# A change to a kernel

A Trainium2 kernel in raw Bass. Each change is traced through the code before it is run; then its result is given, and at the end why.

## The inputs

From the reference program:

~~~python
D_MODEL = 1024
BATCH = 1
SEQ = 512
DEPTH = 1
DEC_BATCH = 8
DEC_SEQ = 1
PAST_LEN = 4096
PAGE_SIZE = 128
S5_GROUP = 16
S5_GROUPS = D_MODEL // 32
S5_WIDTH = S5_GROUPS * S5_GROUP
S5_STATE = 64
S5_DT_MIN = 0.001
S5_DT_MAX = 0.1
M2_INNER = D_MODEL
M2_HEADDIM = 64
M2_HEADS = M2_INNER // M2_HEADDIM
M2_GROUPS = 4
M2_HPG = M2_HEADS // M2_GROUPS
M2_STATE = 128
M2_CONV = 4
M2_CHUNK = 128
M2_CONV_DIM = M2_INNER + 2 * M2_GROUPS * M2_STATE
M2_DT_MIN = 0.001
M2_DT_MAX = 0.1
PEER_HEADS = 8
PEER_NKEYS = 128
PEER_TOPK = 16
PEER_DKEY = 256
PEER_DHALF = PEER_DKEY // 2
PEER_EXPERTS = PEER_NKEYS * PEER_NKEYS
PEER_BLOCK = 128
IN_DIM = S5_WIDTH + M2_INNER + M2_CONV_DIM + M2_HEADS + 2 * D_MODEL
NORM_EPS = 1e-6
GNORM_EPS = 1e-5
kernel_name = "hybrid_s5_ssd_peer_decode_step"
~~~

The reference program's inputs, by name, type and shape:

~~~text
x_prompt: float32 [1, 512, 1024]
x_sample: float32 [8, 1, 1024]
state_s5_re: float32 [1, 8, 32, 64]
state_s5_im: float32 [1, 8, 32, 64]
state_ssm: float32 [1, 8, 16, 64, 128]
state_conv: float32 [1, 8, 3, 2048]
c_prompt: float32 [1, 1024]
c_sample: float32 [8, 1024]
w_ada: float32 [1, 1024, 6144]
b_ada: float32 [1, 6144]
g_norm1: float32 [1, 1024]
g_norm2: float32 [1, 1024]
w_in: float32 [1, 1024, 5648]
s5_a_re: float32 [1, 32, 64]
s5_a_im: float32 [1, 32, 64]
s5_log_dt: float32 [1, 32]
s5_b_re: float32 [1, 32, 64, 16]
s5_b_im: float32 [1, 32, 64, 16]
s5_c_re: float32 [1, 32, 16, 64]
s5_c_im: float32 [1, 32, 16, 64]
s5_d: float32 [1, 32, 16]
s5_w_glu: float32 [1, 512, 512]
s5_b_glu: float32 [1, 512]
w_branch_a: float32 [1, 512, 1024]
conv_w: float32 [1, 4, 2048]
conv_b: float32 [1, 2048]
dt_bias: float32 [1, 16]
a_log: float32 [1, 16]
d_skip: float32 [1, 16]
g_ssm_norm: float32 [1, 1024]
w_branch_b: float32 [1, 1024, 1024]
w_out: float32 [1, 1024, 1024]
w_query: float32 [1, 1024, 2048]
sub_keys: float32 [1, 8, 2, 128, 128]
expert_down: float32 [1, 16384, 1024]
expert_up: float32 [1, 16384, 1024]
g_final: float32 [1024]
w_ada_final: float32 [1024, 2048]
b_ada_final: float32 [2048]
~~~

## The kernel

This version passes the check below. Parts that the changes do not touch are left out, as marked.

~~~python
import math
from contextlib import ExitStack
import numpy as np
import concourse.bass as bass
from concourse import mybir
F32 = mybir.dt.float32
U32 = mybir.dt.uint32
I32 = mybir.dt.int32
ALU = mybir.AluOpType
ACT = mybir.ActivationFunctionType
AX_X = mybir.AxisListType.X
P = 128
# ... lines 13 to 20 left out
NC_ROWS = NS + 1
NMOD = 8
# ... lines 23 to 35 left out
NGR = 4
HPG = 4
PH = 8
NK = 128
TOPK = 16
DQ = PH * 256
NEG = -3.0e38
class Link:
    def __init__(self, eng, sem):
        self.eng, self.sem, self.n = eng, sem, 0
    def __call__(self, ins):
        self.n += 1
        ins.then_inc(self.sem, 1)
        self.eng.wait_ge(self.sem, self.n)
class Arena:
    def __init__(self, tensor):
        self.t = tensor
    def halves(self, at, n=HW, apart=5 * KD * HW):
        return self.t[0:P, at:at + 2 * apart].rearrange("p (a b) -> p a b", b=apart)[:, :, 0:n]
    def __call__(self, at, *shape, rows=P):
        n = int(np.prod(shape))
        v = self.t[0:rows, at:at + n]
        if len(shape) == 2:
            return v.rearrange("p (a b) -> p a b", b=shape[1])
        if len(shape) == 3:
            return v.rearrange("p (a b c) -> p a b c", b=shape[1], c=shape[2])
        return v
class Map:
    W = 53000
    IDENT = 0
    ONES = 128
    GB = 256
    ZS = GB + KD * HW
    MG = ZS + KD * HW
    CV = MG + KD * HW
    OTHER = 5 * KD * HW
    HT = GB + 2 * OTHER
    LOCAL = HT + KD * T
    S5_RING = LOCAL
    SSD_RING = LOCAL + 2 * KD * 512 + 2 * 16 * 256 + 4 * T + 1024
    KEEP = LOCAL
    SCR = KEEP + 2144
    KT = SCR + 4608
    RING = KT + 2 * PH * NK
    H2T = RING + 2 * KD * 256
    QT = H2T + KD * HW
    SC = QT + 2 * HW
    ROWS = SC + 2 * 2 * PH * NK
    Z = ROWS + 4 * D
    SMALL = Z + 4 * 8 * 32
C_U, C_Z, C_X, C_DT, C_G = 0, S5W, S5W + D, S5W + D + CD, S5W + D + CD + NH
def w_in_columns(A, c0, n=512):
    return A["w_in"][0].rearrange("(k p) n -> p k n", p=P)[:, :, c0:c0 + n]
def two(ps_tile):
    return ps_tile[:, :, 0:HW]
def span(h):
    return slice(h * HA, h * HA + HW)
class Kept:
    def __init__(self, mem):
        M = Map.KEEP
        def take(*shape, rows=P):
            nonlocal M
            M += int(np.prod(shape))
            return mem(M - int(np.prod(shape)), *shape, rows=rows)
        self.st = take(NH, HD)
        self.cs = take(L, rows=NH)
        self.tm = take(2 * NB, NH)
        self.ex = take(KD, 17)
        self.vT = take(88)
        self.mask = take(P)
        self.xs_s = take(KD, NS)
        self.ys_s = take(KD, NS)
        assert M <= Map.SCR
def constants(nc, mem, sem):
    ident, ones = mem(Map.IDENT, P), mem(Map.ONES, P)
    s_const = sem("s_const")
    with nc.Block() as block:
        @block.gpsimd
        def _(pool):
            link = Link(pool, s_const)
# ... lines 116 to 122 stand in the diff
    bias = mem(M, 4, 512); M += 4 * 512
    mod = mem(M, 4, 512); M += 4 * 512
    x = mem(Map.GB + Map.OTHER, 5, D)
    c = mem(M, D, rows=NC_ROWS); M += D
    sc = mem(M, D, rows=NC_ROWS); M += D
    cT = mem(M, KD, 32); M += KD * 32
    stat = mem(M, 5); M += 8
    rstd = mem(M, 5); M += 8
    assert M <= Map.W
    g1 = mem(Map.GB, D)
    shift = mem(Map.GB + D, 2, D)
    scale = mem(Map.GB + 3 * D, 2, D)
    hT = mem(Map.HT, KD, T)
    ident = mem(Map.IDENT, P)
    s_c, s_bias, s_x, s_g = sem("cd_c"), sem("cd_bias"), sem("cd_x"), sem("cd_g")
# ... lines 138 to 144 stand in the diff
    s_dve = sem("cd_dve")
    hparts = [(b, half) for b in range(5) for half in range(2)]
    def rows_of(b):
        return P if b < NB else NS
    def strip(j, rows=NC_ROWS):
        return slice(32 * j, 32 * j + rows)
    with nc.Block() as block:
        @block.sync
        def _(sp):
            sp.dma_start(c[0:NS, :], A["c_sample"]).then_inc(s_c, 16)
            sp.dma_start(c[NS:NC_ROWS, :], A["c_prompt"]).then_inc(s_c, 16)
            wa = A["w_ada"][0].rearrange("(k p) n -> p k n", p=P)
            wf = A["w_ada_final"].rearrange("(k p) n -> p k n", p=P)
            def load_w(n):
                i, q = n // 4, n % 4
                src = wa[:, 2 * q:2 * q + 2, 2048 * i:2048 * i + 2048] if i < 3 else wf[:, 2 * q:2 * q + 2, :]
                if i:
                    sp.wait_ge(s_piece, n - 3)
                sp.dma_start(ring[q], src).then_inc(s_w[q], 16)
            load_w(0)
            load_w(1)
            sp.dma_start(x[:, 0:NB, :], A["x_prompt"][0].rearrange("(b p) d -> p b d", p=P)).then_inc(s_x, 16)
            sp.dma_start(x[0:NS, NB, :], A["x_sample"].rearrange("b s d -> (b s) d")).then_inc(s_x, 16)
            load_w(2)
            load_w(3)
            sp.dma_start(g1, A["g_norm1"][0:1, :].partition_broadcast(P)).then_inc(s_g, 16)
            for n in range(4, 16):
                load_w(n)
            sp.wait_ge(s_piece, 16)
            sp.dma_start(mem(Map.S5_RING, KD, 512), w_in_columns(A, C_U)).then_inc(s_first, 16)
        @block.scalar
        def _(act):
            ba = A["b_ada"].rearrange("a (i j n) -> a i j n", j=4, n=512)
            bf = A["b_ada_final"].rearrange("(a j n) -> a j n", a=1, n=512)
            for j in range(4):
                act.dma_start(bias[strip(j), 0:3, :], ba[:, :, j, :].partition_broadcast(NC_ROWS)).then_inc(s_bias, 16)
                act.dma_start(bias[strip(j), 3, :], bf[:, j, :].partition_broadcast(NC_ROWS)).then_inc(s_bias, 16)
            act.wait_ge(s_c, 32)
            nc.scalar.activation(sc, c, ACT.Silu).then_inc(s_silu, 1)
            act.wait_ge(s_x, 32)
            act.wait_ge(s_zero, 2)
            junk = mem(Map.HT, D)
            for b in range(5):
                n = rows_of(b)
                nc.scalar.activation(junk[0:n, :], x[0:n, b, :], ACT.Square,
                                     accum_out=stat[0:n, b:b + 1]).then_inc(s_sq, 1)
                act.wait_ge(s_sq, b + 1)
            act.wait_ge(s_var, 1)
            nc.scalar.activation(rstd, stat, ACT.Sqrt).then_inc(s_rstd, 1)
            def store_mod(i):
                for j in range(4):
                    act.wait_ge(s_mod, 4 * i + j + 1)
                    act.dma_start(mod_d[:, 2048 * i + 512 * j:2048 * i + 512 * j + 512],
                                  mod[strip(j), i, :]).then_inc(s_modw, 16)
            store_mod(0)
            act.wait_ge(s_modw, 64)
# ... lines 201 to 215 stand in the diff
            for k in range(KD):
                last = nc.tensor.transpose(ps[:, 4, k * 16:k * 16 + NC_ROWS], sc[:, k * P:(k + 1) * P],
                                           ident[0:NC_ROWS, 0:NC_ROWS])
            last.then_inc(s_cps, 1)
            pe.wait_ge(s_cT, 1)
            def batch(i):
                for q in range(4):
                    pe.wait_ge(s_w[q], 16 * (i + 1))
                    for k in (2 * q, 2 * q + 1):
                        for j in range(4):
                            last = nc.tensor.matmul(ps[strip(j, 32), i, :], cT[:, k, :],
                                                    ring[q][:, k % 2, 512 * j:512 * j + 512],
                                                    start=(k == 0), stop=(k == KD - 1))
                    last.then_inc(s_piece, 1)
            def turn(n):
                b, half = hparts[n]
                pe.wait_ge(s_h, b + 1)
                if n >= 4:
                    pe.wait_ge(s_hT, n - 3)
                m = rows_of(b)
                for k in range(4):
                    kk = 4 * half + k
# ... lines 238 to 247 stand in the diff
            nc.vector.memset(stat, 1.0).then_inc(s_zero, 1)
            nc.vector.memset(cT, 0.0).then_inc(s_zero, 1)
            dve.wait_ge(s_zero, 2)
            dve.wait_ge(s_cps, 1)
            nc.vector.tensor_copy(cT[:, :, 0:NC_ROWS], ps[:, 4, 0:KD * 16].rearrange("p (k c) -> p k c", c=16)[:, :, 0:NC_ROWS])\
                .then_inc(s_cT, 1)
            dve.wait_ge(s_sq, 5)
            link(nc.vector.tensor_scalar(stat, stat, 1.0 / D, EPS, ALU.mult, ALU.add))
            nc.vector.reciprocal(stat, stat).then_inc(s_var, 1)
            dve.wait_ge(s_bias, 128)
            def evict(i):
                dve.wait_ge(s_piece, 4 * i + 4)
                for j in range(4):
                    nc.vector.tensor_tensor(mod[strip(j), i, :], ps[strip(j), i, :], bias[strip(j), i, :],
                                            ALU.add).then_inc(s_mod, 1)
            evict(0)
            dve.wait_ge(s_rstd, 1)
            dve.wait_ge(s_g, 16)
            dve.wait_ge(s_rows, 64)
            link(nc.vector.scalar_tensor_tensor(out=scale[:, 0, :], in0=scale[:, 0, :], scalar=1.0, in1=g1,
                                                op0=ALU.add, op1=ALU.mult))
            link(nc.vector.scalar_tensor_tensor(out=scale[0:NS, 1, :], in0=scale[0:NS, 1, :], scalar=1.0,
                                                in1=g1[0:NS, :], op0=ALU.add, op1=ALU.mult))
            for b in range(5):
                n, r = rows_of(b), b // NB
                link(nc.vector.scalar_tensor_tensor(out=x[0:n, b, :], in0=x[0:n, b, :], scalar=rstd[0:n, b:b + 1],
                                                    in1=scale[0:n, r, :], op0=ALU.mult, op1=ALU.mult))
                nc.vector.tensor_tensor(x[0:n, b, :], x[0:n, b, :], shift[0:n, r, :], ALU.add).then_inc(s_h, 1)
            for i in range(1, 4):
                evict(i)
TWO_PI = 2.0 * math.pi
CW1 = 6.28125
CW2 = float(np.float32(int((TWO_PI - CW1) * 2 ** 20) / 2 ** 20))
CW3 = TWO_PI - CW1 - CW2
ROUND = 1.5 * 2.0 ** 23
NLEV = 9
V_MAG, V_AR, V_AI, V_FR, V_FI, V_COS = 0, 1, 2, 3, 4, 5
V_SIN = V_COS + NLEV
NV = V_SIN + NLEV
def stage_s5(nc, mem, sem, ps, A, O, s_first, s_ssd):
    hT = mem(Map.HT, KD, T)
    ident = mem(Map.IDENT, P)
    M = Map.LOCAL
    def take(n):
        nonlocal M
        M += n
        return M - n
    def in_halves(at, i):
        return mem.halves(at + i * HW)
    def gA(i):
        return mem.halves(Map.CV + i * HW, apart=KD * HW)
    ring = [mem(take(KD * 512), KD, 512) for _ in range(2)]
    tabs = take(2 * NS5 * TB5)
    RC, RS = mem(tabs, NS5, TB5), mem(tabs + NS5 * TB5, NS5, TB5)
    u = mem(take(4 * T), 4, T)
    LB = mem(take(2 * 4 * P), 2, 4, P)
    CTW = NS5 * P + P
    assert M == Map.SSD_RING, M
    ct = take(2 * CTW)
    CT = [mem(ct + i * CTW, NS5, P) for i in range(2)]
    parbase = Map.ZS
    par = mem(parbase, NV, P, rows=NS5)
    PT = mem(take(NV * NS5), NV, NS5)
    tmp = Map.ZS + NV * P
    ye = take(4 * 512)
    vec = mem(take(P), P, rows=8)
    vT = mem(take(8), 8)
    ldt = mem(take(8), 8, rows=NS5)
    fin = mem(take(2 * NS5), 2, NS5)
    work = Map.CV + Map.OTHER
    s0 = mem(work + 2560, 2, P)
    s0T = mem(take(2 * P), 2, P)
    sn = mem(take(2 * P), 2, NS, NS5)
    so = mem(work + 2048, 2, P)
    fo = mem(work + 2304, 2, P, rows=NS5)
    mark = mem(take(1), 1)
    assert M <= Map.W, M
    bn = mem(work, 2, NS5, G5)
    bb = mem(work + 512, 2, NS5, G5)
    t16 = mem(work + 1024, NS5, G5)
# ... lines 328 to 358 left out
    with nc.Block() as block:
        @block.sync
        def _(sp):
# ... lines 362 to 382 left out
            sp.dma_start(mem(Map.SSD_RING, KD, 512), w_in_columns(A, C_X)).then_inc(s_ssd, 16)
            sp.wait_ge(s_ocp, 4)
            for i in range(2):
                sp.dma_start(O[2 + i][0, 0].rearrange("(s g) p -> s (g p)", g=2), fo[:, i, :]).then_inc(s_out, 16)
                sp.dma_start(O[6 + i][0].rearrange("b (s g) p -> (b s) (g p)", g=2), so[:, i, :]).then_inc(s_out, 16)
# ... lines 388 to 469 left out
        def _(pe):
            def proj(n):
                i, m = n // 4, n % 4
                if n == 0:
                    pe.wait_ge(s_first, 16)
# ... lines 475 to 729 left out
def stage_ssd(nc, mem, sem, ps, A, O, bc_d, s_ssd):
# ... lines 731 to 785 left out
    with nc.Block() as block:
        @block.sync
        def _(sp):
# ... lines 789 to 800 left out
            sp.dma_start(O[9][0, :, 0:2, :], A["state_conv"][0, :, 1:3, :]).then_inc(s_out, 16)
# ... lines 802 to 804 left out
            sp.dma_start(bc_d, bcs).then_inc(s_bcw, 16)
            sp.wait_ge(s_tl, 1)
            sp.dma_start(O[5][0, 0], tl[0:3, :]).then_inc(s_out, 16)
            sp.dma_start(O[9][0, :, 2, :], tl[3:11, :]).then_inc(s_out, 16)
# ... lines 809 to 883 left out
        def _(pe):
# ... lines 885 to 898 left out
            for n in range(NCV):
                i, m = n // 4, n % 4
                if n == 0:
                    pe.wait_ge(s_ssd, 16)
# ... lines 903 to 1068 left out
                tt(xdd, xdt, lm[:, :, P - 1:P].to_broadcast([P, NH, HD]), ALU.mult).then_inc(s_xdd, 1)
                dve.wait_ge(s_xdd, c + 1)
                dve.wait_ge(s_cbm, c + 1)
                tt(by_group(lm), by_group(lm), cbm.unsqueeze(2).to_broadcast([P, NGR, HPG, P]),
                   ALU.mult).then_inc(s_m, 1)
                dve.wait_ge(s_yps, c + 1)
                dve.wait_ge(s_sps, c + 1)
                sps = ps[:, 2:4, :].rearrange("p a (h d) -> p (a h) d", d=HD)
                if c == 0:
                    V.tensor_copy(st, sps).then_inc(s_st, 1)
                for k in range(KD):
                    last = stt(out=cv[0][:, k, chunk(c)], in0=cv[0][:, k, chunk(c)], scalar=ex[:, k, 16:17],
                               in1=ps[:, 6 + k // 4, (k % 4) * P:(k % 4 + 1) * P], op0=ALU.mult, op1=ALU.add)
                last.then_inc(s_yev, 1)
                if c:
                    dve.wait_ge(s_ecs, 2 * c + 2)
                    link(tt(st, st, ecs[:, :, P - 1:P].to_broadcast([P, NH, HD]), ALU.mult))
                    tt(st, st, sps, ALU.add).then_inc(s_st, 1)
            dve.wait_ge(s_yev, 2)
            def scaled(g):
                dve.wait_ge(s_rt, g + 1)
                for k in (2 * g, 2 * g + 1):
                    stt(out=cv[0][:, k, 0:HA], in0=cv[0][:, k, 0:HA], scalar=vT[:, GN + k:GN + k + 1], in1=rs[g],
                        op0=ALU.mult, op1=ALU.mult).then_inc(s_yb, 1)
            for g in range(NGR):
                tt(cv[0][:, 2 * g:2 * g + 2, 0:HA], cv[0][:, 2 * g:2 * g + 2, 0:HA], zs[:, 2 * g:2 * g + 2, 0:HA],
                   ALU.mult).then_inc(s_yg, 1)
            dve.wait_ge(s_yg, NGR)
            dve.wait_ge(s_sq, NGR)
            for g in range(NGR):
                dve.wait_ge(s_nps, g + 1)
                link(ts(rs[g], ps[:, g, 0:HA], 1.0 / 256, G_EPS, ALU.mult, ALU.add))
                V.reciprocal(rs[g], rs[g]).then_inc(s_var, 1)
                if g:
                    scaled(g - 1)
            scaled(NGR - 1)
            for m in range(KD):
                dve.wait_ge(s_br, m + 1)
                tt(tmpo, ps[:, 4 + m % 4, 0:HA], gB[:, m, 0:HA], ALU.mult).then_inc(s_brrd, 1)
                dve.wait_ge(s_brrd, m + 1)
                link(tt(mg[:, m, 0:HA], mg[:, m, 0:HA], tmpo, ALU.add))
class Query:
    def __init__(self, mem):
        self.h2T = mem(Map.H2T, KD, HW)
        self.ring = [mem(Map.RING + i * KD * 256, KD, 256) for i in range(2)]
        self.kT = mem(Map.KT, 2 * PH, NK)
        self.qT = [mem(Map.QT + i * HW, HW) for i in range(2)]
        self.qpad = mem(Map.KEEP, 2 * PH, 64)
        self.blocks = [Map.SC, Map.SC + 2 * PH * NK, Map.GB + Map.OTHER, Map.SCR]
        self.samples = Map.SCR + 2 * PH * NK
        self.mem = mem
    def scores(self, unit, s):
        at = self.samples if unit == NB * PH else self.blocks[unit // PH] + 2 * (unit % PH) * NK
        return self.mem(at + s * NK, NK)
    def load(self, eng, A, i):
        w = A["w_query"][0].rearrange("(k p) n -> p k n", p=P)
        return eng.dma_start(self.ring[i % 2], w[:, :, i * 256:(i + 1) * 256])
    def project(self, nc, ps, t, n):
        for k in range(KD):
            last = nc.tensor.matmul(ps[:, 2 + t % 2, 0:n], self.ring[(t // 2) % 2][:, k, (t % 2) * P:(t % 2 + 1) * P],
                                    self.h2T[:, k, 0:n], start=(k == 0), stop=(k == KD - 1))
        return last
    def keep(self, nc, ps, t, n):
        return nc.scalar.activation(self.qT[t % 2][:, 0:n], ps[:, 2 + t % 2, 0:n], ACT.Copy)
    def keep_samples(self, nc, t):
        h = t // 2
        return nc.scalar.activation(self.qpad[:, t, NS * h:NS * h + NS], self.qT[t % 2][:, HA:HW], ACT.Copy)
    def score(self, nc, ps, h):
        for t in (2 * h, 2 * h + 1):
            for b in range(2):
                last = nc.tensor.matmul(ps[:, 4, (2 * b + t % 2) * P:(2 * b + t % 2 + 1) * P],
                                        self.qT[t % 2][:, b * P:(b + 1) * P], self.kT[:, t, :], start=True, stop=True)
        return last
    def score_samples(self, nc, ps):
        for t in range(2 * PH):
            for r in (0, 64):
                last = nc.tensor.matmul(ps[r:r + 64, 2 + t % 2, 0:NK], self.qpad[:, t, :], self.kT[:, t, :],
                                        start=(t < 2), stop=(t >= 2 * PH - 2))
        return last
    def store(self, nc, ps, h, first):
# ... lines 1149 to 1155 stand in the diff
    h2T, kT = Q.h2T, Q.kT
    wo = [mem(Map.GB, 4, D), mem(Map.CV, 4, D)]
    x1, h2 = mem(Map.HT, 2, D), mem(Map.HT + 2 * D, 2, D)
    gate, scale, shift, g2 = (mem(Map.SCR + i * D, D) for i in range(4))
    junk = mem(Map.ROWS, D)
    kn = mem(Map.ROWS + D, 2 * PH, P)
    scale9, g9 = mem(Map.ROWS + 3 * D, D, rows=NC_ROWS), mem(Map.Z, D, rows=NC_ROWS)
    stat, rstd = mem(Map.SMALL, 2), mem(Map.SMALL + 2, 2)
    hb = ps[:, 6:8, :].rearrange("p a n -> p (a n)")
    s_wo = [sem(f"qy_wo{i}") for i in range(4)]
    s_x, s_rows, s_k, s_nine = (sem("qy_" + n) for n in ("x", "rows", "k", "nine"))
    s_w = [sem(f"qy_w{i}") for i in range(2)]
    s_o, s_ord, s_x1, s_sq, s_var, s_rt, s_h2 = (sem("qy_" + n) for n in ("o", "ord", "x1", "sq", "var", "rt", "h2"))
    s_tp, s_hT, s_kp, s_kT, s_q, s_qT = (sem("qy_" + n) for n in ("tp", "hT", "kp", "kT", "q", "qT"))
    s_s, s_srd, s_s9, s_kept, s_dve = (sem("qy_" + n) for n in ("s", "srd", "s9", "kept", "dve"))
    hparts = [(b, half) for b in range(2) for half in range(2)]
    with nc.Block() as block:
        @block.sync
        def _(sp):
            w = A["w_out"][0].rearrange("(k p) n -> p k n", p=P)
# ... lines 1176 to 1181 stand in the diff
            sp.dma_start(kn, A["sub_keys"][0].rearrange("h s k d -> k (h s) d")).then_inc(s_k, 16)
            for i in range(2):
                Q.load(sp, A, i).then_inc(s_w[i], 16)
            sp.dma_start(scale9, mod_d[:, 4 * D:5 * D]).then_inc(s_nine, 16)
            sp.dma_start(g9, A["g_norm2"][0:1, :].partition_broadcast(NC_ROWS)).then_inc(s_nine, 16)
            sp.wait_ge(s_x1, 2)
            sp.dma_start(keep_d[0:HA, :].rearrange("(b p) d -> p b d", p=P), x1).then_inc(s_kept, 16)
            sp.wait_ge(s_h2, 2)
            sp.dma_start(keep_d[HA:HA + P, :], h2[:, 1, :]).then_inc(s_kept, 16)
            sp.wait_ge(s_s9, 1)
            sp.dma_start(scale_d, scale9).then_inc(s_kept, 16)
            sp.wait_ge(s_kept, 48)
        @block.scalar
        def _(act):
            S = nc.scalar
            for i in range(4):
                act.wait_ge(s_kp, i + 1)
                S.activation(kT[:, 4 * i:4 * i + 4, :], ps[:, 4 + i, :].rearrange("p (k t) -> p k t", k=4),
                             ACT.Copy).then_inc(s_kT, 1)
            for b in range(2):
                act.wait_ge(s_x1, b + 1)
                if b:
                    act.wait_ge(s_sq, b)
                S.activation(junk, x1[:, b, :], ACT.Square, accum_out=stat[:, b:b + 1]).then_inc(s_sq, 1)
                act.wait_ge(s_var, b + 1)
                S.activation(rstd[:, b:b + 1], stat[:, b:b + 1], ACT.Sqrt).then_inc(s_rt, 1)
            for n, (b, half) in enumerate(hparts):
                act.wait_ge(s_tp, n + 1)
                S.activation(h2T[:, 4 * half:4 * half + 4, b * P:(b + 1) * P],
                             ps[:, 4 + n, :].rearrange("p (k t) -> p k t", k=4), ACT.Copy).then_inc(s_hT, 1)
            for t in range(2):
                act.wait_ge(s_q, t + 1)
                Q.keep(nc, ps, t, HA).then_inc(s_qT, 1)
            act.wait_ge(s_s, 1)
            Q.store(nc, ps, 0, 0).then_inc(s_srd, 1)
        @block.tensor
        def _(pe):
            mm = nc.tensor.matmul
            for b in range(2):
                for k in range(KD):
                    if b == 0 and k % 2 == 0:
                        pe.wait_ge(s_wo[k // 2], 16)
                    for j in range(2):
                        last = mm(ps[:, 2 * b + j, :], mg[:, k, b * P:(b + 1) * P], wo[k // 4][:, k % 4, j * 512:(j + 1) * 512],
                                  start=(k == 0), stop=(k == KD - 1))
                last.then_inc(s_o, 1)
            pe.wait_ge(s_k, 16)
            for i in range(4):
                for j in range(4):
                    last = nc.tensor.transpose(ps[:, 4 + i, j * P:(j + 1) * P], kn[:, 4 * i + j, :], ident)
                last.then_inc(s_kp, 1)
            for n, (b, half) in enumerate(hparts):
                pe.wait_ge(s_h2, b + 1)
                pe.wait_ge(s_kT, n + 1)
                for k in range(4):
                    kk = 4 * half + k
                    last = nc.tensor.transpose(ps[:, 4 + n, k * P:(k + 1) * P], h2[:, b, kk * P:(kk + 1) * P], ident)
                last.then_inc(s_tp, 1)
            pe.wait_ge(s_hT, 4)
            pe.wait_ge(s_ord, 2)
            pe.wait_ge(s_w[0], 16)
            for t in range(2):
                Q.project(nc, ps, t, HA).then_inc(s_q, 1)
            pe.wait_ge(s_qT, 2)
            Q.score(nc, ps, 0).then_inc(s_s, 1)
            pe.wait_ge(s_w[1], 16)
        @block.vector
        def _(dve):
            V = nc.vector
            link = Link(dve, s_dve)
            dve.wait_ge(s_rows, 16 * 4)
            link(V.scalar_tensor_tensor(out=scale, in0=scale, scalar=1.0, in1=g2, op0=ALU.add, op1=ALU.mult))
            dve.wait_ge(s_nine, 32)
            V.scalar_tensor_tensor(out=scale9, in0=scale9, scalar=1.0, in1=g9, op0=ALU.add, op1=ALU.mult).then_inc(s_s9, 1)
            dve.wait_ge(s_x, 16)
            for b in range(2):
                dve.wait_ge(s_o, b + 1)
                V.tensor_tensor(h2[:, b, :], ps[:, 2 * b:2 * b + 2, :].rearrange("p a n -> p (a n)"), gate,
                                ALU.mult).then_inc(s_ord, 1)
                dve.wait_ge(s_ord, b + 1)
# ... lines 1262 to 1279 left out
def stage_peer(nc, mem, sem, ps, A, O, mod_d, bc_d, keep_d, scale_d, integers):
# ... lines 1281 to 1345 left out
    S = 2 * NU
# ... lines 1347 to 1411 left out
    with nc.Block() as block:
        @block.sync
        def _(sp):
# ... lines 1415 to 1437 left out
            def load_bc(b):
                sp.dma_start(bcb[b % 2].rearrange("p i g n -> p (i g n)"), bc_d[b:b + 1, :].partition_broadcast(P))\
                    .then_inc(t_bcl[b % 2], 16)
            def sample(b):
                sp.wait_ge(t_hnew, b + 1)
                sp.dma_start(O[8][0, b].rearrange("(k q) p n -> (q p) k n", q=2), h0[b % 2]).then_inc(t_h0w[b % 2], 16)
# ... lines 1444 to 1461 left out
            sp.dma_start(h2a, keep_d[HA:HA + P, :]).then_inc(s_hb, 16)
            sp.wait_ge(t_ho, 2)
            sp.dma_start(O[4][0, 0].rearrange("(k q) p n -> (q p) k n", q=2), hout).then_inc(t_how, 16)
# ... lines 1465 to 1467 left out
            sp.dma_start(gate2[0], mod_d[NS:NC_ROWS, 2 * D:3 * D].partition_broadcast(P)).then_inc(t_gate, 16)
            sp.dma_start(gate2[2], mod_d[0:NS, 2 * D:3 * D]).then_inc(t_gate, 16)
# ... lines 1470 to 1473 left out
            sp.dma_start(scale2[0], scale_d[NS:NC_ROWS, :].partition_broadcast(P)).then_inc(t_scale, 16)
            sp.dma_start(scale2[2], scale_d[0:NS, :]).then_inc(t_scale, 16)
# ... lines 1476 to 1478 left out
            sp.dma_start(shift2[0], mod_d[NS:NC_ROWS, 3 * D:4 * D].partition_broadcast(P)).then_inc(t_shift, 16)
            sp.dma_start(shift2[2], mod_d[0:NS, 3 * D:4 * D]).then_inc(t_shift, 16)
# ... lines 1481 to 1484 left out
            for dst, m in ((gate, 5), (shift, 6), (scale, 7)):
                sp.dma_start(dst[:, 0, :], mod_d[NS:NC_ROWS, m * D:(m + 1) * D].partition_broadcast(P)).then_inc(s_rows, 16)
                sp.dma_start(dst[0:NS, 1, :], mod_d[0:NS, m * D:(m + 1) * D]).then_inc(s_rows, 16)
            for b, row in ((1, x1a), (0, x1z)):
                sp.dma_start(row, keep_d[b * P:(b + 1) * P, :]).then_inc(s_x1a, 16)
            sp.wait_ge(s_top, 2 * PH)
            sp.dma_start(gf, A["g_final"].rearrange("(a n) -> a n", a=1).partition_broadcast(P)).then_inc(s_rows, 16)
            for i, b in enumerate(closings):
                sp.wait_ge(s_y, i + 1)
                if b < NB:
                    sp.dma_start(O[0][0, b * P:(b + 1) * P, :], yb).then_inc(s_out, 16)
                else:
                    sp.dma_start(O[1].rearrange("b s d -> (b s) d"), yb[0:NS, :]).then_inc(s_out, 16)
# ... lines 1498 to 2053 left out
                dve.wait_ge(t_xrt, 1)
                for i in range(3):
                    n = P if i < 2 else NS
                    stt(out=h2b[i][0:n, :], in0=x1b[i][0:n, :], scalar=rstd3[0:n, i:i + 1], in1=scale2[i][0:n, :],
                        op0=ALU.mult, op1=ALU.mult)
                dve.drain()
                for i in range(3):
                    n = P if i < 2 else NS
                    tt(h2b[i][0:n, :], h2b[i][0:n, :], shift2[i][0:n, :], ALU.add).then_inc(t_h2, 1)
                V.memset(Q.qpad, 0.0).then_inc(t_zero, 1)
            late = front()
            dve.wait_ge(s_const, 1)
            done(V.tensor_copy(iota, iotai))
            topk(0)
            for i, u in enumerate(units):
                if u == "samples":
                    products(step_of[S])
                    topk(i + 1)
                    weight(step_of[S])
                    continue
                n, b = step_of[2 * u], u // PH
                if u:
                    next(late, None)
                if u % PH == 0 and u:
                    if b == 1:
                        dve.wait_ge(s_hb, 16)
                    done(V.tensor_copy(hb, hbs[b]))
                products(n)
                if u % 2:
                    weight(n - 1)
                if u == 2 * PH + 1:
                    dve.wait_ge(s_psx, 1)
                    V.tensor_copy(pick, ps[:, 4, 0:NS]).then_inc(s_xs, 1)
                    V.tensor_copy(xs, ps[:, 2:4, :].rearrange("p a n -> p (a n)")).then_inc(s_xs, 1)
                    dve.wait_ge(s_rows, 16 * 7)
                    for r, few in ((0, P), (1, NS)):
                        stt(out=scale[0:few, r, :], in0=scale[0:few, r, :], scalar=1.0, in1=gf[0:few, :],
                            op0=ALU.add, op1=ALU.mult)
                    dve.drain()
                if u % 2:
                    p = u // 2
                    dve.wait_ge(s_eft, p + 1)
                    if p >= 2:
                        dve.wait_ge(s_vused, 2 * (step_of[4 * p - 5] + 1))
                    V.tensor_copy(idxT[p % 2], efT).then_inc(s_idxT, 1)
                c = close_at.get(i)
                if c is not None:
                    k, few, r = closings.index(c), NS if c == NB else P, c // NB
                    if c == NB:
                        close(k, samples_done, ps[0:NS, 2:4, :], NS, 1, x_in[c])
                    else:
                        if c < 2:
                            dve.wait_ge(s_x1a, 32)
                        if c == 0:
                            dve.wait_ge(s_sum0, 1)
                        close(k, block_done[c], sum0 if c == 0 else ps[:, 0:2, :], P, 0, x_in[c])
                if i + 1 < len(units):
                    topk(i + 1)
                weight(n)
                if c is not None:
                    variance(k, few)
                next(late, None)
                products(n + 1)
                if u % 2:
                    weight(n + 1)
                if c is not None:
                    normed(k, few, r)
            close(NB, block_done[NB - 1], ps[:, 0:2, :], P, 0, x_in[NB - 1])
            variance(NB, P)
            normed(NB, P, 0)
def program(nc, A, O):
    with nc.cleanup_on_exit(), ExitStack() as ctx:
        mem = Arena(ctx.enter_context(nc.sbuf_tensor("arena", [P, Map.W], F32)))
        ps = ctx.enter_context(nc.psum_tensor("ps", [P, 8, 512], F32))
        mod_d = nc.dram_tensor("mod_scratch", (NC_ROWS, NMOD * D), F32, kind="Internal").ap()
        bc_d = nc.dram_tensor("bc_scratch", (NS, D), F32, kind="Internal").ap()
        keep_d = nc.dram_tensor("keep_scratch", (3 * P, D), F32, kind="Internal").ap()
        scale_d = nc.dram_tensor("scale_scratch", (NC_ROWS, D), F32, kind="Internal").ap()
        integers = {name: ctx.enter_context(nc.sbuf_tensor(name, [P, n], dtype))[:, :] for name, n, dtype in
                    (("expert0", TOPK, U32), ("expert1", TOPK, U32), ("keys", 2 * TOPK, U32), ("pairs", TOPK, U32),
# ... lines 2134 to 2141 stand in the diff
_INS = ['x_prompt', 'x_sample', 'state_s5_re', 'state_s5_im', 'state_ssm', 'state_conv', 'c_prompt', 'c_sample',
        'w_ada', 'b_ada', 'g_norm1', 'g_norm2', 'w_in', 's5_a_re', 's5_a_im', 's5_log_dt', 's5_b_re', 's5_b_im',
        's5_c_re', 's5_c_im', 's5_d', 's5_w_glu', 's5_b_glu', 'w_branch_a', 'conv_w', 'conv_b', 'dt_bias', 'a_log',
        'd_skip', 'g_ssm_norm', 'w_branch_b', 'w_out', 'w_query', 'sub_keys', 'expert_down', 'expert_up', 'g_final',
        'w_ada_final', 'b_ada_final']
_OUTS = [(1, L, D), (NS, 1, D), (1, 1, NG5, ST5), (1, 1, NG5, ST5), (1, 1, NH, HD, SN), (1, 1, 3, CD),
         (1, NS, NG5, ST5), (1, NS, NG5, ST5), (1, NS, NH, HD, SN), (1, NS, 3, CD)]
def kernel(**inputs):
    import numpy as _np
    import concourse.bacc as _bacc
    from concourse import mybir as _mybir
    from concourse.bass_utils import run_bass_kernel_spmd as _run
    nc = _bacc.Bacc("TRN2", target_bir_lowering=False, num_devices=1)
    arrays, args = {}, {}
    for name in _INS:
        a = _np.ascontiguousarray(inputs[name])
        arrays[f"in_{name}_dram"] = a
        args[name] = nc.dram_tensor(f"in_{name}_dram", a.shape, _mybir.dt.from_np(a.dtype), kind="ExternalInput").ap()
    outs = [nc.dram_tensor(f"out_{i}_dram", shape, _mybir.dt.float32, kind="ExternalOutput").ap()
            for i, shape in enumerate(_OUTS)]
    program(nc, args, outs)
    r = _run(nc, [arrays], core_ids=[0])
    return tuple(r.results[0][f"out_{i}_dram"] for i in range(len(_OUTS)))
~~~

## The check

Each version is built for the chip and then run in the instruction-level simulator with its race detector on. The run must end, and the outputs must be finite and agree with the reference within bounds. A version can fail by a data race, a semaphore race, a deadlock, NaN or inf, wrong values, a read of memory that it has not written, or a refusal by the build. The simulator fills memory that was never written with NaN and refuses most reads of bytes that still belong to an earlier tile. The race detector takes semaphore waits and drains, with what follows from them, as order. Queue order serves between TensorE's matmuls and transposes, except in the row-tile case below; on another engine it does not order a compute instruction's write after an earlier compute instruction's read, whatever the distance. It also counts as data races, when nothing orders them, two engines on one PSUM bank and 32-partition quadrant, reads included; two matmuls from different row tiles of one tiling mode into one bank and quadrant; and two Pool instructions in which different Q7 cores both read or both write the same 16 partitions, the cores being counted from each operand's start partition. A wait on an engine's compute instruction covers its earlier compute instructions. Most reads of SBUF or PSUM bytes last written under another tensor's name are refused, padding included.

## Change 1, to the kernel above

~~~diff
--- before.py
+++ after.py
@@ -116,7 +116,7 @@
             link(nc.gpsimd.memset(mem(Map.IDENT, 2 * P), 1.0))
             link(nc.gpsimd.affine_select(out=ident, in_=ident, compare_op=ALU.is_equal, fill=0.0,
                                          base=0, pattern=[[-1, P]], channel_multiplier=1))
-def stage_condition(nc, mem, sem, ps, A, mod_d, s_first):
+def stage_condition(nc, mem, sem, ps, A, mod_d, s_first, s_modw):
     M = Map.LOCAL
     ring = [mem(M + i * 2 * 2048, 2, 2048) for i in range(4)]
     M += 4 * 2 * 2048
@@ -138,7 +138,6 @@
     s_w = [sem(f"cd_w{i}") for i in range(4)]
     s_silu, s_cps, s_cT = sem("cd_silu"), sem("cd_cps"), sem("cd_cT")
     s_piece, s_mod = sem("cd_piece"), sem("cd_mod")
-    s_modw = sem("cd_modw")
     s_rows = sem("cd_rows")
     s_zero, s_sq, s_var, s_rstd = sem("cd_zero"), sem("cd_sq"), sem("cd_var"), sem("cd_rstd")
     s_h, s_hps, s_hT = sem("cd_h"), sem("cd_hps"), sem("cd_hT")
@@ -201,15 +200,15 @@
             for dst, m in ((shift, 0), (scale, 1)):
                 act.dma_start(dst[:, 0, :], mod_d[NS:NC_ROWS, m * D:(m + 1) * D].partition_broadcast(P)).then_inc(s_rows, 16)
                 act.dma_start(dst[0:NS, 1, :], mod_d[0:NS, m * D:(m + 1) * D]).then_inc(s_rows, 16)
+            for i in range(1, 3):
+                store_mod(i)
             for n, (b, half) in enumerate(hparts):
                 act.wait_ge(s_hps, n + 1)
                 m = rows_of(b)
                 nc.scalar.activation(hT[:, 4 * half:4 * half + 4, b * P:b * P + m],
                                      ps[:, 4 + n % 4, :].rearrange("p (k t) -> p k t", k=4)[:, :, 0:m],
                                      ACT.Copy).then_inc(s_hT, 1)
-            for i in range(1, 4):
-                store_mod(i)
-            act.wait_ge(s_modw, 256)
+            store_mod(3)
         @block.tensor
         def _(pe):
             pe.wait_ge(s_silu, 1)
@@ -238,10 +237,11 @@
                     last = nc.tensor.transpose(ps[:, 4 + n % 4, k * P:k * P + m],
                                                x[0:m, b, kk * P:(kk + 1) * P], ident[0:m, 0:m])
                 last.then_inc(s_hps, 1)
-            for i in range(4):
+            for i in range(3):
                 batch(i)
             for n in range(len(hparts)):
                 turn(n)
+            batch(3)
         @block.vector
         def _(dve):
             link = Link(dve, s_dve)
@@ -1149,7 +1149,7 @@
         a, b = self.blocks[first], self.blocks[first + 1]
         nc.scalar.activation(self.mem(a + 2 * h * NK, 2 * NK), ps[:, 4, 0:2 * NK], ACT.Copy)
         return nc.scalar.activation(self.mem(b + 2 * h * NK, 2 * NK), ps[:, 4, 2 * NK:4 * NK], ACT.Copy)
-def stage_query(nc, mem, sem, ps, A, mod_d, keep_d, scale_d):
+def stage_query(nc, mem, sem, ps, A, mod_d, keep_d, scale_d, s_modw):
     mg = mem(Map.MG, KD, HW)
     ident = mem(Map.IDENT, P)
     Q = Query(mem)
@@ -1176,6 +1176,7 @@
             for i in range(4):
                 sp.dma_start(wo[i // 2][:, 2 * (i % 2):2 * (i % 2) + 2, :], w[:, 2 * i:2 * i + 2, :]).then_inc(s_wo[i], 16)
             sp.dma_start(x1, A["x_prompt"][0, 0:HA, :].rearrange("(b p) d -> p b d", p=P)).then_inc(s_x, 16)
+            sp.wait_ge(s_modw, 256)
             for dst, m in ((gate, 2), (shift, 3), (scale, 4)):
                 sp.dma_start(dst, mod_d[NS:NC_ROWS, m * D:(m + 1) * D].partition_broadcast(P)).then_inc(s_rows, 16)
             sp.dma_start(g2, A["g_norm2"][0:1, :].partition_broadcast(P)).then_inc(s_rows, 16)
@@ -2134,8 +2135,9 @@
                      ("halves", 2 * TOPK, U32), ("counting", TOPK, I32), ("rows0", 2 * TOPK, U32), ("rows1", 2 * TOPK, U32),
                      ("sample", GATE, U32))}
         s_s5, s_ssd = nc.alloc_semaphore("first_s5"), nc.alloc_semaphore("first_ssd")
-        for stage, more in ((constants, ()), (stage_condition, (ps, A, mod_d, s_s5)),
-                            (stage_s5, (ps, A, O, s_s5, s_ssd)), (stage_ssd, (ps, A, O, bc_d, s_ssd)), (stage_query, (ps, A, mod_d, keep_d, scale_d)),
+        s_modw = nc.alloc_semaphore("mod_written")
+        for stage, more in ((constants, ()), (stage_condition, (ps, A, mod_d, s_s5, s_modw)),
+                            (stage_s5, (ps, A, O, s_s5, s_ssd)), (stage_ssd, (ps, A, O, bc_d, s_ssd)), (stage_query, (ps, A, mod_d, keep_d, scale_d, s_modw)),
                             (stage_peer, (ps, A, O, mod_d, bc_d, keep_d, scale_d, integers))):
             with nc.cleanup_on_exit():
                 stage(nc, mem, nc.alloc_semaphore, *more)
~~~

### Trace

1. The hunks, in order.
 - `stage_condition` takes `s_modw` as a parameter, and the local `sem("cd_modw")` goes.
 - ACT: `store_mod(1)` and `store_mod(2)` move ahead of the `hT` copies, `store_mod(3)` follows them, and `act.wait_ge(s_modw, 256)` is removed.
 - PE: `batch(3)` (PSUM bank 3) moves behind the ten `turn`s (banks 4 to 7).
 - `stage_query` takes `s_modw`, and SP waits for 256 there before loading `gate`, `shift` and `scale` from `mod_d`.
 - `program` allocates `mod_written` and passes it to those two stages only.

2. Does the new order deadlock? PE runs `batch(0)`, `batch(1)`, `batch(2)`, needing `s_w[q]` at 16, 32, 48. SP's `load_w(n)` waits for `s_piece >= n - 3`: 1 for n=4, 8 for n=11, 12 for n=15. Twelve pieces come from the first three batches, so all sixteen loads can be issued before the turns. `s_piece` 12 does not depend on any turn.

3. DVE: `evict(0)` needs `s_piece` 4. Then it waits for `s_rstd`, `s_g` and `s_rows` 64. ACT gives `s_rows` through four DMAs after `store_mod(0)` and `s_modw` 64; these need only `s_mod` 4. DVE then makes `x`, raising `s_h` to 5, and runs `evict(1)` at `s_piece` 8, `evict(2)` at 12, `evict(3)` at 16.

4. ACT: `store_mod(1)` waits for `s_mod` 5 to 8 and `store_mod(2)` for 9 to 12. Those follow from step 3 with no need of `hT`. PE meanwhile does turns 0 to 3, then turn 4 waits for `s_hT` 1. ACT reaches its first copy once `s_mod` is 12, so turn 4 proceeds; turn 9 waits for `s_hT` 6, which ACT gives after copying turn 5. After turn 9 PE does `batch(3)`, `s_piece` reaches 16, DVE evicts, `s_mod` reaches 16, ACT stores. No cycle.

5. PSUM: does `batch(3)` meet another engine? It writes bank 3, one 32-row strip per j. The turns and ACT's copies use banks 4 to 7. DVE reads bank 3 only in `evict(3)`, after `dve.wait_ge(s_piece, 16)`. The first matmul of each strip has `start=(k == 0)`. All operands take K=128, so there are no differing row tiles. Clean.

6. Semaphore counts: the wait for 64 on `s_modw` comes before stores 5 to 16 are issued, so only the first four DMAs can meet it. The wait for 256 in `stage_query` equals 16 stores times 16, the full sum. It is allocated outside each stage's `nc.cleanup_on_exit()`, next to `s_s5`, which already crosses stages in this way. The counts hold.

7. DRAM: do readers of `mod_d` wait? `stage_query` reads columns 2048 to 5119 on SP after the wait for 256. Its later reads (`scale9`) are behind it on the same SP stream. `stage_peer` reads columns 2D to 4D and 5D to 8D, issued after SP passed that wait. The reads of `mod_d` in `stage_condition` cover 0 to 2047, ordered by `s_modw` 64. The DRAM side is therefore ordered.

8. The SBUF side: what did the removed wait also protect? The stores read `mod[strip(j), i, :]` from SBUF. `mod` lies at LOCAL + 16384 (ring, 4 x 2 x 2048) + 2048 (bias) = LOCAL + 18432, length 2048. So `mod[:, 3, :]` is LOCAL + 19968 to 20479, `mod[:, 1, :]` is 18944 to 19455 and `mod[:, 2, :]` is 19456 to 19967. Formerly the ACT stream could not leave the block until all sixteen reads had landed. Now it leaves right after issuing the last four.

9. Who writes those bytes next? `stage_s5` uses LOCAL afresh. Its assertion `M == Map.SSD_RING` follows ring (2 x 4096 = 8192), `tabs` (8192, by the formula of `SSD_RING`), `u` (4T) and `LB` (1024). T covers 512 rows plus 8 samples, since `hT` takes b*P+m up to 520; with T = 520, `u` is 16384 to 18463, `LB` is 18464 to 19487 and `ct` starts at 19488. Hence `mod[:, 1, :]` lies inside `LB`, and `mod[:, 3, :]` lies inside `CT[0]` (2048 words from 19488). The writers of `LB` and `CT` are left out.

10. One writer is printed: `sp.dma_start(mem(Map.SSD_RING, KD, 512), w_in_columns(A, C_X)).then_inc(s_ssd, 16)` in `stage_s5`. It writes LOCAL + 19488 to 23583 on all partitions, covering the whole of `mod[:, 3, :]` and most of `mod[:, 2, :]`. The stores read partitions 32j to 32j+8 of the same words.

11. Is there an order between the store's read and that write? `stage_s5` receives `s_first` and `s_ssd`, not `s_modw`; the object is a local of `program`, so the left-out lines of `stage_s5` cannot wait on it by that name. The next wait on it is in `stage_query`, two stages later. `s_first` is incremented by an SP load after `s_piece` 16, and says nothing about the completion of ACT's stores 5 to 16.

12. Could the end of the block close this? ACT's arrival there shows the DMAs were issued. The Trainium skill's DMA page states that nothing orders DMAs across the 16 engines and that the completion semaphore is the order an author has. The code relies on no such closing: the load of `S5_RING` is left in flight over the same boundary and PE waits for it with `pe.wait_ge(s_first, 16)`, and `stage_query` ends with its own `sp.wait_ge(s_kept, 48)`. So the boundary does not order an unfinished DMA read of ACT's stores. On time alone the stores probably finish long before the `SSD_RING` load, but a detector that goes by order does not count distance.

13. Would values or NaN show first? The stores move about 9 rows of 2 KiB each, and the overwriting comes later, so the data would likely be right. The hazard is met as a missing order, not as a wrong number.

14. Ranking: deadlock, PSUM, DRAM and the semaphore counts are closed by steps 2 to 7. The one fault is certain on every schedule: stores of `mod` read SBUF that `stage_s5` reuses with no wait on `s_modw` in between. The earliest conflict would be whichever unseen write to `LB` or `CT` comes first, and at the latest the printed load of `SSD_RING`. The forecast is a data race in SBUF.

Verdict before the run: it fails with a data race (chance of passing: 7 in 100).

### Result

The version failed with a data race.

~~~text
RaceCondition: Single-core race (core 0)
WRITE(arena) without proper synchronization with prior op READ(arena) that updates mod_written to 144, but this WRITE only waited on mod_written >= 64. The prior op is SDMA packets on HWDGE queue of Activation (qActDynamicHW) engines 0,1,2,3,4,5,6,7,8 (#20 on engine 0).
Prior Instruction I-167 : ACT DMACopy wait:S[cd_mod]>=9 out=[dt.float32@mod_scratch_set+4096:[[8192, 9], [1, 512]]] in=[dt.float32@arena_set+44992:[[53000, 9], [1, 512]]] queue=qActDynamicHW mode=Copy oob_is_err=True cce_op=AluOpType.bypass single_packet=False ant_dge_precooked=True  update:S[mod_written]+=16
Current Instruction I-537 :  PL Memset out=[dt.float32@arena_set+45024:[[53000, 128], [1, 4352]]] mode=Const constant=0  update:S[s5_zero]++1
~~~

## Trying a fix

Steps 8 to 11 and 14 found this fault. `mod_written` 144 is store nine, `mod[strip(0), 2, :]`, at words 44992 to 45503; Pool's memset in I-537 starts at 45024, `ct`, and ordered only by 64. ACT must wait for 256 before leaving `stage_condition`, since Pool's lines are unseen.

~~~diff
--- before.py
+++ after.py
@@ -210,4 +210,5 @@
                                      ACT.Copy).then_inc(s_hT, 1)
             store_mod(3)
+            act.wait_ge(s_modw, 256)
         @block.tensor
         def _(pe):
~~~

Sixteen stores of 16 give exactly 256, so ACT reaches the block's end only after every read of `mod` has landed, and Pool's memset comes behind that, as in the passing kernel. Nothing that produces the sixteen stores needs ACT afterwards, so no cycle arises. The reordered batches, turns and stores stay, and the later wait on SP becomes redundant. The remaining risk is a second fault in that reordering which this race hid; steps 2 to 6 hold. Chance of passing: 93 in 100.

The patched version passed the check.

The run confirms that ACT's wait orders the later writes after the stores' reads, and the check found no second fault in the moved batch, turns and stores; the patch was not run on a chip. The patch cures the fault. It gives up the overlap of the last stores with the start of `stage_s5`. A wait there before each writer of these words could keep some of it, but Pool's lines are left out.

## Why change 1 failed

The rule is in the message: an engine's write over bytes that a DMA reads must be ordered after that DMA's completion. The Trainium skill's DMA page says that only the full completion count shows a transfer is done. Before the change, ACT's wait for 256 at the end of `stage_condition` protected `mod`.

A chip is exposed too: a late store could put zeros into `mod_d`. The Memset also covers `mod[:, 3, :]`, whose stores are issued last before the block ends, so the printed lines do not show how likely that is; not run.

The trace in hindsight. Step 8 decided it, asking what else the removed wait protected; steps 9 and 11 carried it through. The recount agrees with their numbers: `mod` at LOCAL + 18432, `mod[:, 2, :]` at 19456 to 19967, `ct` at 19488. Steps 2 to 6 hold as well, and the patched version keeps the order they examined.

The trace did not name the reported pair: step 9 left the writers of `CT` open because those lines are left out, and step 10 used the `SSD_RING` load as the printed example. The message names a Pool Memset instead, and it bears out the doubt in step 12 that the block's end orders an unfinished DMA read of ACT's stores. Step 13's view that values would be right is a guess, not run.

To carry over. When a wait on DMA stores moves to a later stage because the stored DRAM data is needed only there, check also the SBUF that those stores read: the next stage may reuse it, and issuing a store does not show that its read is done.
